# A change to a kernel

A Trainium2 kernel in raw Bass. Each change is traced through the code before it is run; then its result is given, and at the end why.

## The inputs

From the reference program:

~~~python
D_MODEL = 1024
BATCH = 1
SEQ = 2048
DEPTH = 1
DEC_BATCH = 8
DEC_SEQ = 16
PAST_LEN = 4096
CHUNK = 64
POOL_WINDOWS = (2, 4, 8, 16)
POOL_PAST = max(POOL_WINDOWS) - 1
POOL_WIDTH = D_MODEL // 4
POOL_GROUP = POOL_WIDTH // len(POOL_WINDOWS)
CONV_WIDTH = 3 * D_MODEL // 8
CONV_K = 31
SCONV_WIDTH = D_MODEL - POOL_WIDTH - CONV_WIDTH
SCONV_K = 3
MIX_WIDTH = POOL_WIDTH + CONV_WIDTH + SCONV_WIDTH
IN_WIDTH = POOL_WIDTH + 2 * CONV_WIDTH + 3 * SCONV_WIDTH
D_FF = -(-8 * D_MODEL // (3 * 256)) * 256
EPS = 1e-6
kernel_name = 'hybrid_pool_conv_streaming_step'
_drawn_inputs = setup_inputs
def setup_inputs(seed: int = 0) -> dict:
    key = jax.random.key(seed)
    ks = jax.random.split(key, 25)
    f32 = jnp.float32
    def nrm(k, shape, s):
        return jax.random.normal(k, shape, f32) * s
    D = D_MODEL
    return {
        'x_prompt': nrm(ks[0], (BATCH, SEQ, D), 1.0),
        'x_sample': nrm(ks[1], (DEC_BATCH, DEC_SEQ, D), 1.0),
        'c_prompt': nrm(ks[2], (BATCH, D), 1.0),
        'c_sample': nrm(ks[3], (DEC_BATCH, D), 1.0),
        'state_pool': nrm(ks[4], (DEPTH, DEC_BATCH, POOL_PAST, POOL_WIDTH), 1.0),
        'state_conv': nrm(ks[5], (DEPTH, DEC_BATCH, CONV_K - 1, CONV_WIDTH), 0.5),
        'state_sconv': nrm(ks[6], (DEPTH, DEC_BATCH, SCONV_K - 1, SCONV_WIDTH), 1.0),
        'w_ada': nrm(ks[7], (DEPTH, D, 6 * D), 0.5 * D ** -0.5),
        'b_ada': nrm(ks[8], (DEPTH, 6 * D), 0.02),
        'g_pre_mix': 1.0 + nrm(ks[9], (DEPTH, D), 0.05),
        'g_post_mix': 1.0 + nrm(ks[10], (DEPTH, D), 0.05),
        'g_pre_ffn': 1.0 + nrm(ks[11], (DEPTH, D), 0.05),
        'g_post_ffn': 1.0 + nrm(ks[12], (DEPTH, D), 0.05),
        'w_in': nrm(ks[13], (DEPTH, D, IN_WIDTH), D ** -0.5),
        'w_pool': nrm(ks[14], (DEPTH, len(POOL_WINDOWS), POOL_GROUP, POOL_GROUP), POOL_GROUP ** -0.5),
        's_pool': 1.0 + nrm(ks[15], (DEPTH, POOL_WIDTH), 0.05),
        'w_dw': nrm(ks[16], (DEPTH, CONV_K, CONV_WIDTH), CONV_K ** -0.5),
        'b_dw': nrm(ks[17], (DEPTH, CONV_WIDTH), 0.02),
        'ln_g': 1.0 + nrm(ks[18], (DEPTH, CONV_WIDTH), 0.05),
        'ln_b': nrm(ks[19], (DEPTH, CONV_WIDTH), 0.02),
        'w_sc': nrm(ks[20], (DEPTH, SCONV_K, SCONV_WIDTH), SCONV_K ** -0.5),
        'w_out': nrm(ks[21], (DEPTH, MIX_WIDTH, D), MIX_WIDTH ** -0.5),
        'w_gate': nrm(ks[22], (DEPTH, D, D_FF), D ** -0.5),
        'w_up': nrm(ks[23], (DEPTH, D, D_FF), D ** -0.5),
        'w_down': nrm(ks[24], (DEPTH, D_FF, D), D_FF ** -0.5),
    }
def setup_inputs(seed=0):
    import zlib
    import numpy as np
    out = dict(_drawn_inputs(seed))
    spreads = {}
    factors = {'g_post_mix': 3.474,
     'g_pre_ffn': 2.9,
     'g_post_ffn': 4.042,
     's_pool': 7.748,
     'b_dw': 8.0,
     'ln_g': 7.315,
     'ln_b': 37.401}
    for name, (base, spread) in spreads.items():
        noise = np.random.default_rng([zlib.crc32(name.encode()), seed]).standard_normal(out[name].shape)
        drawn = base * np.exp(spread * noise) if base else spread * noise
        out[name] = __import__('jax').numpy.asarray(drawn.astype(out[name].dtype))
    for name, factor in factors.items():
        out[name] = (out[name] * factor).astype(out[name].dtype)
    return out
~~~

## The kernel

This version passes the check below. Parts that the changes do not touch are left out, as marked.

~~~python
from contextlib import ExitStack
import concourse.bass as bass
from concourse import mybir
F32 = mybir.dt.float32
F32R = mybir.dt.float32r
BF16 = mybir.dt.bfloat16
ALU = mybir.AluOpType
ACT = mybir.ActivationFunctionType
P = 128
D = 1024
KD = D // P
T_SAMPLE, T_PROMPT = 128, 2048
SEQS, STEPS = 8, 16
TILES = (T_SAMPLE + T_PROMPT) // P
TB = 3
NT = [2, 3, 3, 3, 3, 3]
NB = len(NT)
# ... lines 18 to 23 left out
ROWS = 1 + SEQS
C_PAD, STRIPS = 32, 4
BIAS = C_PAD * (STRIPS - 1) + ROWS
# ... lines 27 to 35 left out
NF = FF // P
ORDER = [("a", 0), ("g", 0), ("a", 1), ("g", 1), ("a", 2), ("g", 2), ("h", 0), ("c", 0), ("b", 0),
         ("h", 1), ("c", 1), ("b", 1), ("h", 2), ("c", 2), ("b", 2), ("x", 0), ("x", 1)]
NIN = len(ORDER)
# ... lines 40 to 49 left out
EARLY = 6
# ... lines 51 to 58 left out
STREAM = [("in", 0, j_) for j_ in range(NIN)]
# ... lines 60 to 77 left out
    return sum(not whole(i) for i in range(n + 1))
UNIT = {key: n for n, key in enumerate(STREAM)}
NORMS = [("M", 0), ("M", 1), ("F", 0)]
RES = [("mix", 0)]
# ... lines 82 to 97 left out
C_ID, C_EPS, C_NHALF = 0, P, P + TB
C_END = C_NHALF + TB
# ... lines 100 to 106 left out
        self.sem, self.n = sem, 0
# ... lines 108 to 111 left out
def norm(kind, b):
    return NORMS.index((kind, b))
def tiles_before_norm(q):
    return sum(NT[b] for _, b in NORMS[:q])
def by_channel(q):
# ... lines 117 to 124 stand in the diff
    kind, b = RES[r]
    if NT[b] == 2:
        return [0, 1]
    return [2, 0, 1] if kind == "ffn" else [1, 0, 2] if b == NB - 1 else [0, 1, 2]
BY_TILE = [RES.index(("mix", NB - 1)), len(RES) - 1]
def tile_ends(r, i):
    return (NT[NB - 1] - 1) * BY_TILE.index(r) + i + 1
def res_tile(r, t):
    return tiles_before_res(r) + tile_order(r).index(t) + 1
def res_all(r):
    return tiles_before_res(r + 1)
def evac_count(b, j):
    return NIN * b + j + 1
# ... lines 138 to 141 left out
def build(nc, x_all, x_cols, c_all, consts, consts_a, cols, gpost, b_ada, w_ada, w_mix, w_pool, w_gu, w_dn,
# ... lines 143 to 145 left out
    with ctx:
        def sb(name, shape, dt=F32, scope=ctx, align=ALIGN):
            return scope.enter_context(nc.sbuf_tensor(name, shape, dt, align_bytes=align))
        def sem(name):
            return ctx.enter_context(nc.semaphore(name))
        whi = sb("whi", [P, RING, D], F32R, align=OPERAND)
        with ExitStack() as under:
            pre = sb("pre", [P, PRE_END, D], scope=under, align=OPERAND)
        h_hi = sb("h_hi", [P, KD, N], F32R, align=OPERAND)
        h_lo = sb("h_lo", [P, KD, N], F32R, align=OPERAND)
        with ExitStack() as under:
            raw = sb("raw", [P, RING, D], scope=under, align=OPERAND)
        wlo = sb("wlo", [P, RING, D], F32R, align=OPERAND)
# ... lines 159 to 168 left out
        gate1 = sb("gate1", [P, D])
        gate2 = sb("gate2", [P, D])
        gate2_first = sb("gate2_first", [P, D])
# ... lines 172 to 177 stand in the diff
        ssq_m = sb("ssq_m", [P, TB])
        rstd_m = sb("rstd_m", [P, TB])
        w_pl = sb("w_pl", [P, NPOOL, P])
# ... lines 181 to 184 left out
        with ExitStack() as under:
            mod = sb("mod", [MOD_K, 3, D], scope=under)
# ... lines 187 to 192 left out
            c_s = sb("c_s", [P, KD, C_PAD], scope=under)
            gate1_first = sb("gate1_first", [P, D], scope=under)
# ... lines 195 to 201 left out
        ps = ctx.enter_context(nc.psum_tensor("ps", [P, 8, 512], F32))
# ... lines 203 to 238 left out
        w_lo = sem("w_lo")
        w_used = sem("w_used")
        x_ssq = sem("x_ssq")
# ... lines 242 to 247 stand in the diff
        h_lo_ready = sem("h_lo_ready")
        evac_done = sem("evac_done")
        z_ready = sem("z_ready")
# ... lines 251 to 268 left out
        mix_read = sem("mix_read")
# ... lines 270 to 285 left out
        def four_place(f, i):
            if f % 2:
                return (gate1, gate2, gate1_first, gate2_first)[i][:, :]
            return xr[:, i, :] if i < TB else u[:, :, :].rearrange("p j n -> p (j n)")[:, 0:D]
# ... lines 290 to 302 left out
        def y_high(i):
            if Y[i][0] == "g":
                return y_ws[:, Y[i][1], 0:N]
            kind, j = HIGH[Y[i]]
# ... lines 307 to 312 stand in the diff
            if b == 1 and j == NIN - 1:
                return 4
            if b == 0 and j < PARTS0:
                return (4, 5, 7, 2)[j]
            return j % 2
        def t_bank(q, k):
            return k % 2 + (2 if q == norm("F", 0) else 0)
        def ada_bank(g):
            return 2 + g % 2
# ... lines 322 to 328 stand in the diff
            return xt[:, :, :].rearrange("p t d -> p (t d)").rearrange("p (k n) -> p k n", k=KD)[:, k, :]
        def norm_row():
            return ps[:, 0, 0:N]
# ... lines 332 to 335 left out
        def _(sp):
            def source(n):
# ... lines 338 to 340 left out
                if key[0] == "out":
                    return w_mix[NIN + key[2]]
                if key[0] == "gu":
                    return w_gu[2 * key[2] + key[3]]
                return w_dn[key[2]]
            def load(*key):
                n = UNIT[key]
                if n >= RING:
                    sp.wait_ge(w_used, n - RING + 1)
# ... lines 350 to 352 left out
            def load_x(b):
                for t in range(NT[b]):
                    sp.dma_start(xt[:, t, :], x_v[:, T0[b] + t, :]).then_inc(x_landed, 16)
            def load_res(src, b):
                for t in range(NT[b]):
                    sp.dma_start(xr[:, t, :], src[:, T0[b] + t, :]).then_inc(res_landed, 16)
            def store(dst, kind, b):
                sp.wait_ge(res_tiles, res_all(RES.index((kind, b))))
                sp.dma_start(dst[:, T0[b]:T0[b] + NT[b], :], xr[:, 0:NT[b], :]).then_inc(stored, 16)
            def wait_stored(kind, b):
                sp.wait_ge(stored, 16 * (RES.index((kind, b)) + 1))
# ... lines 364 to 367 left out
            for i in range(STRIPS):
                sp.dma_start(pre[:, PRE_PLACE[i // STRIPS] + i % STRIPS, :], w_ada[i]).then_inc(pre_landed[0], 16)
            sp.dma_start(mod[BIAS:MOD_K, :, :], b_ada[:, 0:3]).then_inc(bias_landed[0], 16)
            sp.dma_start(con_a[:, :], consts_a).then_inc(const_landed, 16)
            for i in range(STRIPS, PRE):
# ... lines 373 to 375 left out
                sp.dma_start(pre[:, PRE_PLACE[i // STRIPS] + i % STRIPS, :], w_ada[i]).then_inc(pre_landed[i // STRIPS], 16)
            def load_four(f):
                if f >= 2:
                    sp.wait_ge(four_used, f - 1)
                for i in range(STRIPS):
                    sp.dma_start(four_place(f, i), w_ada[STRIPS * FOURS[f] + i]).then_inc(four_landed[f], 16)
            for j in range(PARTS0, NIN):
# ... lines 383 to 391 left out
                if j == 8:
                    sp.wait_ge(t_full, KD)
# ... lines 394 to 408 left out
                    load_four(4)
            load_four(5)
            load_four(6)
# ... lines 412 to 417 stand in the diff
            def load_gate(i):
                sp.wait_ge(gates_stored, 16 * (i + 1))
                sp.dma_start((gate1, gate2)[i][:, :], gates[i, 0:1, :].to_broadcast([P, D])).then_inc(gate_landed[i], 16)
                for q in range(SEQS):
                    sp.dma_start((gate1_first, gate2_first)[i][q * STEPS:(q + 1) * STEPS, :],
                                 gates[i, q + 1:q + 2, :].to_broadcast([STEPS, D])).then_inc(gate_landed[i], 16)
            def store_states(last):
# ... lines 425 to 429 left out
                for src, dst in (((xa[:, :, n:n + PAST], o_pool_p), (u[:, :, n:n + HIST], o_conv_p),
# ... lines 431 to 433 left out
                    sp.dma_start(dst, src).then_inc(states_stored, 16)
            for c in range(NB):
                for k in range(NMIX):
                    load("out", c, k)
                    if c == 0 and k == 1:
                        sp.wait_ge(four_used, len(FOURS))
                        for i, dst in enumerate((gate1, gate2)):
                            sp.dma_start(dst[0:ROWS, :], gpost[i:i + 1, :].to_broadcast([ROWS, D])).then_inc(gpost_landed, 16)
# ... lines 442 to 444 left out
                if c + 1 < NB:
                    for j in range(0 if c else EARLY, NIN):
# ... lines 447 to 449 left out
                        if c == 0 and j == NIN - 3:
                            store_gate(1)
                        if c == 0 and j == NIN - 1:
                            load_gate(1)
                        if c == 0 and j == EARLY + 2:
                            store_states(False)
                        if j == 12:
# ... lines 457 to 464 stand in the diff
                        if c == NB - 1 and k == 11:
# ... lines 466 to 478 stand in the diff
                    if m == 7 and c:
                        store(y_v, "ffn", c - 1)
                    if m == 9:
                        if c:
# ... lines 483 to 489 stand in the diff
                        else:
                            load_res(*((x_v, c + 1) if c + 1 < NB else (x1_v, c)))
                    if m == 17 and c + 2 < NB:
                        sp.wait_ge(x_ssq, tiles_before_norm(norm("M", c + 2) + 1))
# ... lines 494 to 498 left out
            r = RES.index(("ffn", NB - 1))
            for t in tile_order(r)[:-1]:
                sp.wait_ge(res_tiles, res_tile(r, t))
# ... lines 502 to 505 left out
            sp.wait_ge(res_tiles, res_tile(r, t))
            sp.dma_start(y_v[:, T0[NB - 1] + t, 512:D], xr[:, t, 512:D]).then_inc(stored, 16)
            sp.wait_ge(states_stored, 16 * 6)
            sp.wait_ge(stored, 16 * (len(RES) + NT[NB - 1]))
        @block.tensor
        def _(pe):
# ... lines 512 to 515 left out
            def ada_group(g):
                if g >= 2:
                    pe.wait_ge(ada_read, g - 1)
                pe.wait_ge(pre_landed[g], 16 * STRIPS)
# ... lines 520 to 526 left out
            def ada_units(f):
                q = FOURS[f]
                g, k0 = STRIPS * q // KD, STRIPS * q % KD
                if f == 0:
                    pe.wait_ge(evac_done, evac_count(0, PARTS0 - 1))
                if k0 == 0:
                    pe.wait_ge(ada_read, max(GROUPS, PART_READ[g] - 2))
                pe.wait_ge(four_landed[f], 16 * STRIPS)
# ... lines 535 to 553 left out
            def gate_rows(i):
# ... lines 555 to 558 left out
                    pe.wait_ge(mod_ready, 2 * GROUPS + 2)
                for h in range(2):
                    last = mm(ps[0:ROWS, 6 + h, :], con_a[0:MOD_K, E_FOLD:E_FOLD + ROWS],
                              mod[:, PART_ROW[(2, 5)[i]], 512 * h:512 * h + 512], True, True)
# ... lines 563 to 569 stand in the diff
                if k >= ahead:
                    pe.wait_ge(t_read, KD * q + k - ahead + 1)
                for t in range(NT[NORMS[q][1]]):
                    last = nc.tensor.transpose(ps[:, t_bank(q, k), t * P:(t + 1) * P], xt[:, t, k * P:(k + 1) * P], ident)
                last.then_inc(t_full, 1)
            def norm_rows(q):
                pe.wait_ge(x_rstd, q + 1)
                for t in range(NT[NORMS[q][1]]):
                    last = mm(norm_row()[:, t * P:(t + 1) * P], rstd_x[:, t:t + 1].to_broadcast([P, P]), ident, True, True)
                last.then_inc(rows_full, 1)
            def by_columns(n, out, q, w, wait_h, free=False):
                s = n % RING
                w_h, w_l = chan(whi[:, s, :]), chan(wlo[:, s, :])
                for k in range(KD):
                    if wait_h:
                        pe.wait_ge(h_lo_ready, KD * q + k + 1)
# ... lines 586 to 590 left out
                last.then_inc(w_used, 1)
            def project_whole(j):
                pe.wait_ge(evac_done, evac_count(0, j - 2))
                first_unit(j, range(KD))
            def first_unit(j, ks):
# ... lines 596 to 599 left out
                for k in ks:
                    if j < PARTS0:
                        pe.wait_ge(t_read, k + 1)
                    last = mm(ps[:, in_bank(0, j), 0:NT[0] * P], chan(raw[:, n % RING, :])[:, k, :], h_first[:, k, :], k == 0, k == KD - 1)
                if ks[-1] == KD - 1:
                    last.then_inc(w_used, 1)
            def project(b, j):
                n, q, w = UNIT["in", b, j], norm("M", b), NT[b] * P
                if in_bank(b, j) == 4:
                    pe.wait_ge(mix_read, res_all(0))
                elif b == 0 and j < PARTS0 + 2:
                    pe.wait_ge(t_read, KD)
                elif j >= 2:
                    pe.wait_ge(evac_done, evac_count(b, j - 2))
                elif b == 1:
                    pe.wait_ge(t_read, KD * (q + 1))
# ... lines 616 to 619 left out
            def by_rows(r, tiles, units, before=None):
                for t in tiles:
                    for n, high, low, first, end, parts, count in units:
# ... lines 623 to 633 left out
                        if t == tiles[-1]:
                            last.then_inc(w_used, 1)
                        elif end and r in BY_TILE:
                            last.then_inc(tile_done, 1)
            def mix_out(c, k):
                n, r = UNIT["out", c, k], RES.index(("mix", c))
                def before(t):
                    if r and t < NT[RES[r - 1][1]]:
                        pe.wait_ge(mix_read, res_tile(r - 1, t))
# ... lines 643 to 652 left out
            def down(b, ks):
                r, units = RES.index(("ffn", b)), []
                for k in ks:
                    at = NF * b + k
                    units.append((UNIT["dn", b, k], g_hi[:, at % G_RING, :], g_lo[:, at % G_RING, :], k == 0, k == NF - 1,
                                  g_lo_ready, at + 1))
                def before(t):
                    if t < NT[RES[r - 1][1]] and sum_bank(r - 1, t) == sum_bank(r, t):
                        pe.wait_ge(mix_read, res_tile(r - 1, t))
                    if t == TB - 1:
# ... lines 663 to 665 left out
            def gate_up(b, m):
                q, w = norm("F", b), NT[b] * P
                for i in range(2):
                    n = UNIT["gu", b, m, i]
                    if m >= 2:
# ... lines 671 to 678 stand in the diff
                    by_columns(n, ps[:, gu_bank(m, i), 0:w], q, w, m == 0 and i == 0)
            def statistics(b, i):
                w = NT[b] * P
# ... lines 682 to 688 left out
                elif b:
# ... lines 690 to 693 left out
                elif i == 2:
# ... lines 695 to 745 left out
            pe.wait_ge(evac_done, evac_count(0, NIN - 1))
# ... lines 747 to 764 left out
            for c in range(NB):
                for k in range(NMIX):
                    mix_out(c, k)
                    if 0 < c < NB - 1:
                        if k == 0:
                            pe.wait_ge(silu_ready, ff_count(c - 1, NF - 2))
                            pe.wait_ge(g_ready, ff_count(c - 1, NF - 2))
                            norm_rows(norm("M", c + 1))
                if c + 1 < NB:
                    for j in range(0 if c else EARLY, NIN):
# ... lines 775 to 778 left out
                        if c == 0:
                            for ch in F_AFTER.get(j, ()):
                                transposes(norm("F", 0), ch)
# ... lines 782 to 792 stand in the diff
                        for i in range(3):
                            statistics(c + 1, i)
                    if c + 1 < NB and m == STATS_AT[c] + VAR_BEHIND[c]:
# ... lines 796 to 801 left out
        def _(act):
# ... lines 803 to 807 left out
            def ahead(*key):
                n = UNIT[key] + LEAD
                if n < TOTAL and not whole(n):
                    high(n)
            def x_square(q, t, i=None):
                kind, b = NORMS[q]
                if by_channel(q):
                    if t == 0:
                        act.wait_ge(sq_landed, 16 * sum(NT[2:b + 1]))
                    src = xr[:, t, :]
                elif kind == "M":
                    if t == 0:
                        act.wait_ge(x_landed, 16 * (loads_before_norm(q) + NT[b]))
                    src = xt[:, t, :]
                else:
                    act.wait_ge(res_tiles, res_tile(RES.index(("mix", b)), t))
                    src = xr[:, t, :]
# ... lines 825 to 829 left out
            def x_normalise(q, t):
                kind, b = NORMS[q]
                if t == 0:
                    act.wait_ge(x_rstd, q + 1)
                    if kind == "F":
                        act.wait_ge(h_lo_ready, KD * q)
                src = xt if kind == "M" else xr
                i = nc.scalar.activation(xt[:, t, :], src[:, t, :], ACT.Copy, scale=rstd_x[:, t:t + 1])
                if t == NT[b] - 1:
                    i.then_inc(xn_ready, 1)
            def mix_squares(kind, b):
# ... lines 841 to 843 left out
                for i, t in enumerate(tile_order(r)):
                    if r in BY_TILE and i < NT[b] - 1:
                        act.wait_ge(tile_done, tile_ends(r, i))
                    else:
                        act.wait_ge(w_used, UNIT[("out", b, NMIX - 1) if kind == "mix" else ("dn", b, NF - 1)] + 1)
                    if tiles_before_res(r) + i:
                        act.wait_ge(mix_ssq, tiles_before_res(r) + i)
                    nc.scalar.activation(junk[:, :], bank_pair(sum_bank(r, t)), ACT.Square, scale=D ** -0.5,
                                         accum_out=ssq_m[:, t:t + 1]).then_inc(mix_ssq, 1)
            def modulate(q, k):
                kind, b = NORMS[q]
                ph, w, c0 = int(kind == "F"), NT[b] * P, P if b == 0 else 0
                if q == 0:
                    act.wait_ge(mod_ready, 2 * (k // 2) + 2)
                elif k == 0:
                    act.wait_ge(mod_ready, 2 * GROUPS + 2 * ph)
# ... lines 860 to 865 stand in the diff
                        act.wait_ge(h_lo_ready, KD * q + k - 1)
                    src = ps[:, t_bank(q, k), c0:w]
                if b == 0:
                    act.wait_ge(sample_mod, KD * ph + k + 1)
                nc.scalar.activation(h_float(q, k)[:, c0:w], src, ACT.Identity,
                                     scale=shsc[:, 2 * ph + 1, k, 0:1], bias=shsc[:, 2 * ph, k, 0:1])\
                    .then_inc(t_read, 1)
            def h_split(q, k):
                w = NT[NORMS[q][1]] * P
                act.wait_ge(t_read, KD * q + k + 1)
                if q == 0:
# ... lines 877 to 882 stand in the diff
                w = NT[b] * P
                act.wait_ge(w_used, UNIT["in", b, j] + 1)
                src = ps[:, in_bank(b, j), 0:w]
                if kind != "x":
                    dst = early[:, j, :] if b == 1 and j < EARLY else pslot(kind, c)[:, 0:w]
                    i = nc.scalar.activation(dst, src, ACT.Sigmoid if kind == "g" else ACT.Copy)
                elif b == 0:
                    act.wait_ge(state_landed, 48)
                    own.step(nc.scalar.activation(
                        xa_s[:, c, :, PAST:], src[:, 0:P].rearrange("p (s t) -> p s t", s=SEQS), ACT.Copy))
                    i = nc.scalar.activation(xa[:, c, PAST:PAST + w - P], src[:, P:], ACT.Copy)
                else:
                    i = nc.scalar.activation(xa[:, c, PAST:PAST + w], src, ACT.Copy)
                i.then_inc(evac_done, 1)
# ... lines 897 to 945 left out
            def hidden_high(b, k):
                at = NF * b + k
                act.wait_ge(g_ready, at + 1)
                if at >= G_RING:
                    b0, k0 = divmod(at - G_RING, NF)
                    act.wait_ge(w_used, UNIT["dn", b0, k0] + 1)
# ... lines 952 to 959 left out
            def group_out(g):
                act.wait_ge(pre_used, g + 1)
                src = ps[0:BIAS, ada_bank(g), :].rearrange("p (i n) -> p i n", i=2)
                nc.scalar.activation(mod[0:BIAS, 0:2, 2 * P * g:2 * P * (g + 1)], src, ACT.Copy).then_inc(ada_read, 1)
            def ada_out(g):
                act.wait_ge(four_used, FOURS.index(2 * g + 1) + 1)
# ... lines 966 to 1023 left out
            for c in range(NB):
# ... lines 1025 to 1032 left out
                if c + 1 < NB:
                    j0 = 0 if c else EARLY
                    for j in range(j0, NIN):
# ... lines 1036 to 1045 left out
                        if j == j0 + 3:
                            for t in range(NT[c]):
                                x_square(norm("F", c), t)
                        if j == j0 + 5:
                            for t in range(NT[c]):
                                x_normalise(norm("F", c), t)
                        if c and j >= NIN - 2:
                            hidden_high(c - 1, j - (NIN - 2))
                if c:
                    if c + 1 == NB:
                        mix_squares("mix", c)
                    for k in range(NF):
                        ahead("dn", c - 1, k)
                        if k + 2 < NF and (k or c < NB - 1):
                            hidden_high(c - 1, k + 2)
                        if c + 1 == NB and k == 2:
                            for i, t in enumerate(tile_order(RES.index(("mix", c)))):
                                x_square(norm("F", c), t, i)
                        if c + 1 == NB and k == 4:
                            for t in range(NT[c]):
                                x_normalise(norm("F", c), t)
                        ch = (k - 6) // 2
                        if k >= 6 and k % 2 == 0 and ch < KD:
                            modulate(norm("F", c), ch)
                            h_split(norm("F", c), ch)
                for m in range(NF):
                    if c and m == 0:
                        mix_squares("ffn", c - 1)
                    for i in range(2):
                        ahead("gu", c, m, i)
                    if c + 1 < NB and m == STATS_AT[c] + VAR_BEHIND[c] - 1:
                        sum_split(c + 1, 3)
                    act.wait_ge(w_used, UNIT["gu", c, m, 0] + 1)
# ... lines 1079 to 1083 left out
                    if c + 2 < NB and m == 12:
                        for t in range(NT[c + 2]):
                            x_square(norm("M", c + 2), t)
# ... lines 1087 to 1160 left out
        def _(dve):
# ... lines 1162 to 1177 left out
            def columns(i, bank, ks):
                n = len(ks)
                dve.wait_ge(cols_full, ks[0] // 2 + 1 if i == 0 else GROUPS + 1)
                src = ps[:, bank, 0:2 * n * ROWS].rearrange("p (i k r) -> p i k r", i=2, r=ROWS)
                at, g0 = slice(ks[0], ks[0] + n), (Q_G1, Q_G2)[i] + ks[0]
                nc.vector.tensor_copy(shsc[:, 2 * i, at, :], src[:, 0, :, :]).then_inc(mod_ready, 1)
# ... lines 1184 to 1189 left out
            def modulate_samples(q, k):
                ph = int(NORMS[q][0] == "F")
                if k % 2 == 0 if q == 0 else k == 0:
                    dve.wait_ge(mod_ready, 2 * GROUPS + 2 if ph else k + 2)
                dve.wait_ge(t_full, KD * q + k + 1)
                if ph:
                    dve.wait_ge(states_stored, 48)
                dst = seqs(h_float(q, k)[:, 0:P])
                after(own.step(tt(dst, seqs(ps[:, t_bank(q, k), 0:P]),
                                  shsc[:, 2 * ph + 1, k, 1:ROWS].unsqueeze(2).to_broadcast([P, SEQS, STEPS]), ALU.mult)))
                tt(dst, dst, shsc[:, 2 * ph, k, 1:ROWS].unsqueeze(2).to_broadcast([P, SEQS, STEPS]), ALU.add)\
                    .then_inc(sample_mod, 1)
            def scale(q, k):
                b = NORMS[q][1]
                if k == 0:
                    dve.wait_ge(cols_landed, 16 * (b - 1))
# ... lines 1206 to 1211 stand in the diff
                tt(h_lo[:, k, 0:w], h_float(q, k)[:, 0:w], h_hi[:, k, 0:w].bitcast(F32), ALU.subtract)\
                    .then_inc(h_lo_ready, 1)
            def hidden_low(b, k):
# ... lines 1215 to 1218 left out
            def weigh(kind, b, i):
                r = RES.index((kind, b))
                t = tile_order(r)[i]
                if i == 0:
                    c = b if kind == "mix" else b + 1
# ... lines 1224 to 1230 stand in the diff
                if b == 0 and i == 0:
                    dve.wait_ge(gate_landed[int(kind == "ffn")], 16 * (1 + SEQS))
                tt(xt[:, t, :], bank_pair(sum_bank(r, t)), by[:, :], ALU.mult).then_inc(mix_read, 1)
            def join(kind, b, i):
                r = RES.index((kind, b))
# ... lines 1236 to 1238 left out
                if i < 2 or r == len(RES) - 1:
                    dve.wait_ge(mix_rstd, 2 * r + 1 + i)
                dve.wait_ge(mix_read, res_tile(r, t))
                if r == len(RES) - 1 and i == NT[b] - 1:
                    stt(xr[:, t, 0:512], xt[:, t, 0:512], rstd_m[:, t:t + 1], xr[:, t, 0:512], ALU.mult, ALU.add)\
                        .then_inc(last_half, 1)
                    stt(xr[:, t, 512:D], xt[:, t, 512:D], rstd_m[:, t:t + 1], xr[:, t, 512:D], ALU.mult, ALU.add)\
                        .then_inc(res_tiles, 1)
                else:
                    stt(xr[:, t, :], xt[:, t, :], rstd_m[:, t:t + 1], xr[:, t, :], ALU.mult, ALU.add)\
# ... lines 1249 to 1254 left out
            def mixing(b):
                first = b == 0
                c0 = P if first else 0
# ... lines 1258 to 1274 left out
                def glu(j):
                    dve.wait_ge(evac_done, evac_count(b, ORDER.index(("g", j))))
# ... lines 1277 to 1287 left out
                def tap(j, k, at):
# ... lines 1289 to 1291 left out
                    elif k == TAPS - 1:
                        z = tokens("a", j)
                        if b == 1:
                            dve.wait_ge(w_used, UNIT["out", 0, NMIX - 1] + 1)
# ... lines 1296 to 1306 left out
                def short_conv(j):
                    dve.wait_ge(evac_done, evac_count(b, ORDER.index(("b", j))))
# ... lines 1309 to 1346 left out
                def pooling(c):
                    dve.wait_ge(evac_done, evac_count(b, ORDER.index(("x", c))))
# ... lines 1349 to 1433 left out
            def sum_z(b):
                dve.wait_ge(z_ready, NCONV * (b + 1))
                dve.wait_ge(evac_done, evac_count(b, NIN - 1))
# ... lines 1437 to 1513 left out
            for c in range(NB):
                for k in range(NMIX):
# ... lines 1516 to 1518 left out
                    if 0 < c < NB - 1:
                        if k == 0:
                            scale(norm("M", c + 1), 0)
                            scale(norm("M", c + 1), 1)
                        for ch in CHUNKS_AFTER.get(k, []):
                            if ch + 2 < KD:
                                scale(norm("M", c + 1), ch + 2)
                            h_rest(norm("M", c + 1), ch)
                    elif c and k >= NMIX - G_RING:
# ... lines 1528 to 1530 left out
                if c + 1 < NB:
                    j0 = 0 if c else EARLY
                    for j in range(j0, NIN):
# ... lines 1534 to 1539 stand in the diff
                            for ch in F_AFTER.get(j, ()):
                                modulate_samples(norm("F", 0), ch)
                        if c == 0 and j == NIN - 1:
                            for ch in range(KD):
                                h_rest(norm("F", 0), ch)
                        first, count = IN_PROJ[c + 1]
                        if j >= first and j != j0 + 1:
                            advance(mixer, count)
                        if c and j >= NIN - 2:
                            hidden_low(c - 1, j - (NIN - 2))
                if c:
                    if c + 1 == NB:
                        for i in range(NT[c]):
                            weigh("mix", c, i)
                    for k in range(NF):
                        ahead("dn", c - 1, k)
                        if k + 2 < NF and (k or c < NB - 1):
# ... lines 1557 to 1562 stand in the diff
                        if c + 1 < NB:
                            advance(mixer, IN_DOWN)
                for m in range(NF):
                    if c and m == 0:
                        residual("ffn", c - 1)
                    for i in range(2):
                        ahead("gu", c, m, i)
                    if c + 1 < NB:
# ... lines 1571 to 1573 left out
                        elif m == s - 2:
                            finish(mixer)
                            sum_z(c + 1)
                        elif m == s - 1:
                            sum_rest(c + 1, 2)
                        elif m == s + 1:
                            centre(c + 1)
                            y_rest(c + 1, 0, NY1)
                        elif m == s + 2:
# ... lines 1583 to 1593 left out
                    dve.wait_ge(w_used, UNIT["gu", c, m, 1] + 1)
# ... lines 1595 to 1605 left out
def kernel(x_prompt, x_sample, c_prompt, c_sample, state_pool, state_conv, state_sconv,
# ... lines 1607 to 1614 left out
    def channel_cols(a):
        n, ch = a.shape
# ... lines 1617 to 1638 left out
    def stationary_units(w):
        return w.reshape(KD, P, -1, P).transpose(2, 1, 0, 3).reshape(-1, P, D)
    wi = stationary_units(np.asarray(w_in)[0])
    w_mix = np.concatenate([np.stack([wi[COL0[kind] // P + j] for kind, j in ORDER]),
                            np.asarray(w_out)[0].reshape(NMIX, P, D)[[Y_ROW[kind] + j for kind, j in Y]]])
    w_gu = np.stack([stationary_units(np.asarray(w_gate)[0]), stationary_units(np.asarray(w_up)[0])], axis=1)\
        .reshape(2 * NF, P, D)
    w_dn = np.asarray(w_down)[0].reshape(NF, P, D)
    wa = np.asarray(w_ada)[0].reshape(KD, P, 6, D).transpose(2, 0, 1, 3)
    wa_groups = wa[:2].reshape(2, KD, P, GROUPS, 2, P).transpose(3, 0, 4, 2, 1, 5).reshape(PRE, P, D)
    wa = np.concatenate([wa_groups, wa[2:].reshape(4 * KD, P, D)])
    def state_cols(a):
        bb, rows, ch = a.shape
        a = a.transpose(2, 0, 1).reshape(ch // P, P, bb, rows).transpose(1, 0, 2, 3)
        return np.concatenate([a, np.zeros((P, ch // P, bb, STEPS), a.dtype)], axis=3)
    ins = dict(x_all=x_all, x_cols=x_cols, c_all=c_all, consts=consts, consts_a=consts_a, cols=cols, gpost=gpost,
               b_ada=np.asarray(b_ada).reshape(1, 6, D), w_ada=wa, w_mix=w_mix, w_pool=np.asarray(w_pool)[0], w_gu=w_gu, w_dn=w_dn,
               st_pool=state_cols(np.asarray(state_pool)[0]), st_conv=state_cols(np.asarray(state_conv)[0]),
               st_sconv=state_cols(np.asarray(state_sconv)[0]))
# ... lines 1658 to 1664 stand in the diff
    aps.append(nc.dram_tensor("x1_all", (TILES * P, D), F32, kind="Internal").ap())
    aps.append(nc.dram_tensor("gates", (2, ROWS, D), F32, kind="Internal").ap())
    build(nc, *aps)
    r = run_bass_kernel_spmd(nc, [{f"in_{k}": v for k, v in ins.items()}], core_ids=[0]).results[0]
# ... lines 1669 to 1672 left out
    return (c(y[T_SAMPLE:].reshape(1, T_PROMPT, D)), c(y[:T_SAMPLE].reshape(SEQS, STEPS, D)),
            state_rows(r["out_o_pool_p"], 1), state_rows(r["out_o_conv_p"], 1), state_rows(r["out_o_sconv_p"], 1),
            *(state_rows(r["out_" + n][..., STEPS:], SEQS) for n in ("o_pool_s", "o_conv_s", "o_sconv_s")))
~~~

## The check

Each version is built for the chip and then run in the instruction-level simulator with its race detector on. The run must end, and the outputs must be finite and agree with the reference within bounds. A version can fail by a data race, a semaphore race, a deadlock, NaN or inf, wrong values, a read of memory that it has not written, or a refusal by the build. The simulator fills memory that was never written with NaN and refuses most reads of bytes that still belong to an earlier tile.

## Change 1, to the kernel above

~~~diff
--- before.py
+++ after.py
@@ -117,8 +117,14 @@
     return NORMS[q][0] == "M" and NORMS[q][1] >= 2
 def loads_before_norm(q):
     return sum(NT[b] for kind, b in NORMS[:q] if kind == "M" and b < 2)
+def turned(q):
+    return NORMS[q][0] == "F" and NORMS[q][1] >= 1
+def normalised(q):
+    return sum(not by_channel(i) for i in range(q))
 def transposed(q):
-    return sum(not by_channel(i) for i in range(q))
+    return sum(not by_channel(i) and not turned(i) for i in range(q))
+def turned_tiles(q):
+    return sum(NT[NORMS[i][1]] for i in range(q) if turned(i))
 def tiles_before_res(r):
     return sum(NT[b] for _, b in RES[:r])
 def tile_order(r):
@@ -172,6 +178,7 @@
         h_f = sb("h_f", [P, 2, N])
         xt = sb("xt", [P, TB, D])
         xr = sb("xr", [P, TB, D])
+        turn = sb("turn", [P, TB, D])
         junk = sb("junk", [P, D], BF16)
         ssq_x = sb("ssq_x", [P, TB])
         rstd_x = sb("rstd_x", [P, TB])
@@ -242,6 +249,8 @@
         x_rstd = sem("x_rstd")
         xn_ready = sem("xn_ready")
         t_full = sem("t_full")
+        turn_full = sem("turn_full")
+        turn_landed = sem("turn_landed")
         t_read = sem("t_read")
         sample_mod = sem("sample_mod")
         h_hi_ready = sem("h_hi_ready")
@@ -307,6 +316,8 @@
             return y_pr[:, SLOT[kind] + j, :]
         def sum_bank(r, t):
             return 0 if r == RES.index(("mix", NB - 1)) and t == 0 else 2 + 2 * t
+        def strips(ap, s):
+            return ap[C_PAD * s:C_PAD * (s + 1)]
         def bank_pair(bank):
             return ps[:, bank:bank + 2, :].rearrange("p a n -> p (a n)")
         def in_bank(b, j):
@@ -322,7 +333,7 @@
         def h_float(q, k):
             if NORMS[q][1] == 0:
                 return (h_wait if q else h_first)[:, k, :]
-            if by_channel(q):
+            if by_channel(q) or turned(q):
                 return x_chunk(k)
             return h_f[:, k % 2, :]
         def x_chunk(k):
@@ -412,6 +423,16 @@
             sp.wait_ge(cols_full, GROUPS + 1)
             sp.dma_start(mod[BIAS:MOD_K, 0:1, :], b_ada[:, 5:6]).then_inc(bias_landed[2], 16)
             load_four(7)
+            def turn_back(b):
+                q = norm("F", b)
+                for t in range(NT[b]):
+                    sp.wait_ge(turn_full, turned_tiles(q) + t + 1)
+                    for a in range(STRIPS):
+                        for s in range(STRIPS):
+                            src = strips(turn[:, t, :], a).rearrange("p (k m) -> p k m", k=KD)[:, :, C_PAD * s:C_PAD * (s + 1)]
+                            n0 = t * P + C_PAD * a
+                            dst = strips(xt[:, :, :].rearrange("p t d -> p (t d)").rearrange("p (k n) -> p k n", k=KD), s)
+                            sp.dma_start(dst[:, :, n0:n0 + C_PAD], src).then_inc(turn_landed, 16)
             def store_gate(i):
                 sp.wait_ge(gates_made, i + 1)
                 sp.dma_start(gates[i], (gate1, gate2)[i][0:ROWS, :]).then_inc(gates_stored, 16)
@@ -457,8 +478,10 @@
                             store(x1_v, "mix", c)
                         if j == 15 and c:
                             wait_stored("mix", c)
-                            sp.wait_ge(xn_ready, transposed(norm("F", c) + 1))
+                            sp.wait_ge(xn_ready, normalised(norm("F", c) + 1))
                             load_res(x1_v, c - 1)
+                        if j == 16 and c:
+                            turn_back(c)
                 if c:
                     for k in range(NF):
                         load("dn", c - 1, k)
@@ -466,13 +489,17 @@
                             store(x1_v, "mix", c)
                         if c == NB - 1 and k == 14:
                             wait_stored("mix", c)
-                            sp.wait_ge(xn_ready, transposed(norm("F", c) + 1))
+                            sp.wait_ge(xn_ready, normalised(norm("F", c) + 1))
                             load_res(x1_v, c - 1)
+                            turn_back(c)
                 for m in range(NF):
                     for i in range(2):
                         load("gu", c, m, i)
                     if m == 4 and c + 2 < NB:
-                        sp.wait_ge(t_full, KD * transposed(norm("F", c) + 1))
+                        if turned(norm("F", c)):
+                            sp.wait_ge(h_lo_ready, KD * (norm("F", c) + 1))
+                        else:
+                            sp.wait_ge(t_full, KD * transposed(norm("F", c) + 1))
                         if c:
                             sp.wait_ge(res_tiles, res_all(RES.index(("ffn", c - 1))))
                         sp.dma_start(xt[:, :, :].rearrange("p t d -> p (t d)"), x_cols[c]).then_inc(cols_landed, 16)
@@ -483,7 +510,7 @@
                             wait_stored("ffn", c - 1)
                         else:
                             wait_stored("mix", 0)
-                            sp.wait_ge(xn_ready, transposed(norm("F", 0) + 1))
+                            sp.wait_ge(xn_ready, normalised(norm("F", 0) + 1))
                         if c + 2 < NB:
                             for t in range(NT[c + 2]):
                                 sp.dma_start(xr[:, t, :], x_v[:, T0[c + 2] + t, :]).then_inc(sq_landed, 16)
@@ -563,7 +590,7 @@
                 last.then_inc(gates_full, 1)
             def transposes(q, k):
                 if k == 0:
-                    pe.wait_ge(xn_ready, transposed(q + 1))
+                    pe.wait_ge(xn_ready, normalised(q + 1))
                 if q == norm("F", 0) and k < 2:
                     pe.wait_ge(mix_read, res_all(0))
                 ahead = 2
@@ -671,8 +698,10 @@
                         pe.wait_ge(g_ready if i else silu_ready, ff_count(b, m - 2))
                     elif m == 0 and b == 0:
                         pe.wait_ge(evac_done, evac_count(1, NIN - 2))
+                    elif m == 0 and b + 1 < NB:
+                        pe.wait_ge(evac_done, evac_count(b + 1, NIN - 2 + i))
                     elif m == 0:
-                        pe.wait_ge(t_read, KD * q + KD - 1 + i)
+                        pe.wait_ge(mix_read, res_tile(RES.index(("mix", b)), 0))
                     elif i == 0:
                         pe.wait_ge(mix_read, res_tile(RES.index(("ffn", b - 1)), NT[b - 1] - 1) if b else res_all(0))
                     wait_split(n)
@@ -782,11 +811,6 @@
                 if c:
                     for k in range(NF):
                         down(c - 1, [k])
-                        ch = (k - 6) // 2
-                        if k >= 6 and k % 2 == 0 and ch < KD:
-                            if ch == 0 and c + 1 < NB:
-                                pe.wait_ge(evac_done, evac_count(c + 1, NIN - 1))
-                            transposes(norm("F", c), ch)
                 for m in range(NF):
                     if c + 1 < NB and m == STATS_AT[c]:
                         pe.wait_ge(mix_read, res_all(RES.index(("ffn", c - 1)) if c else 0))
@@ -860,6 +884,9 @@
                 if by_channel(q):
                     act.wait_ge(x_scaled, KD * (b - 2) + k + 1)
                     src = x_chunk(k)[:, c0:w]
+                elif turned(q):
+                    act.wait_ge(turn_landed, 16 * STRIPS * STRIPS * turned_tiles(q + 1))
+                    src = x_chunk(k)[:, c0:w]
                 else:
                     act.wait_ge(t_full, KD * transposed(q) + k + 1)
                     if q and q != norm("F", 0):
@@ -877,6 +904,9 @@
                     act.wait_ge(pre_used, 3)
                 if q == norm("F", 0):
                     act.wait_ge(*((h_free, k + 1) if k < KD - 1 else (w_used, UNIT["in", 1, NIN - 1] + 1)))
+                if turned(q):
+                    b = NORMS[q][1]
+                    act.wait_ge(w_used, UNIT[("in", b + 1, NIN - 1) if b + 1 < NB else ("gu", b - 1, NF - 1, 1)] + 1)
                 nc.scalar.activation(h_hi[:, k, 0:w], h_float(q, k)[:, 0:w], ACT.Copy).then_inc(h_hi_ready, 1)
             def evacuate(b, j):
                 kind, c = ORDER[j]
@@ -1206,6 +1236,12 @@
                     dve.wait_ge(rows_full, b - 1)
                 w = NT[b] * P
                 tt(x_chunk(k)[:, 0:w], x_chunk(k)[:, 0:w], norm_row()[:, 0:w], ALU.mult).then_inc(x_scaled, 1)
+            def turn_tile(b, t):
+                q = norm("F", b)
+                dve.wait_ge(xn_ready, normalised(q + 1))
+                if t == 0:
+                    dve.wait_ge(turn_landed, 16 * STRIPS * STRIPS * turned_tiles(q))
+                nc.vector.transpose(turn[:, t, :], xt[:, t, :]).then_inc(turn_full, 1)
             def h_rest(q, k):
                 w = NT[NORMS[q][1]] * P
                 dve.wait_ge(h_hi_ready, KD * q + k + 1)
@@ -1224,7 +1260,7 @@
                     if kind == "mix":
                         dve.wait_ge(h_lo_ready, KD * norm("F", c))
                     else:
-                        dve.wait_ge(t_full, KD * transposed(norm("F", c) + 1 if c < NB else len(NORMS)))
+                        dve.wait_ge(h_lo_ready, KD * (norm("F", c) + 1 if c < NB else len(NORMS)))
                 dve.wait_ge(mix_ssq, tiles_before_res(r) + i + 1)
                 by = (gate1_first if kind == "mix" else gate2_first) if b == 0 and t == 0 else \
                     (gate1 if kind == "mix" else gate2)
@@ -1534,6 +1570,8 @@
                         ahead("in", c + 1, j)
                         if j == j0 + 1:
                             residual("mix", c)
+                        if c and j0 + 7 <= j < j0 + 7 + NT[c]:
+                            turn_tile(c, j - j0 - 7)
                         if c == 0 and j == j0 + 2:
                             gate(1)
                         if c == 0:
@@ -1557,6 +1595,8 @@
                             hidden_low(c - 1, k + 2)
                         if c + 1 == NB and k < NT[c]:
                             join("mix", c, k)
+                        if c + 1 == NB and 5 <= k < 5 + NT[c]:
+                            turn_tile(c, k - 5)
                         ch = (k - 6) // 2
                         if k >= 6 and k % 2 == 0 and ch < KD:
                             h_rest(norm("F", c), ch)
@@ -1658,7 +1698,7 @@
     outs = dict(y_all=(TILES * P, D), o_pool_p=(P, NPOOL, PAST), o_conv_p=(P, NCONV, HIST),
                 o_sconv_p=(P, NSC, SHIST), o_pool_s=(P, NPOOL, SEQS, PAST + STEPS),
                 o_conv_s=(P, NCONV, SEQS, HIST + STEPS), o_sconv_s=(P, NSC, SEQS, SHIST + STEPS))
-    nc = bacc.Bacc("TRN2", target_bir_lowering=False, num_devices=1)
+    nc = bacc.Bacc("TRN2", target_bir_lowering=False, num_devices=1, dynamic_dma_scratch_size=1024)
     ins = {k: c(v) for k, v in ins.items()}
     aps = [nc.dram_tensor(f"in_{k}", v.shape, F32, kind="ExternalInput").ap() for k, v in ins.items()]
     aps += [nc.dram_tensor(f"out_{k}", s, F32, kind="ExternalOutput").ap() for k, s in outs.items()]
~~~

### Trace

1. The diff, hunk by hunk.
- Helpers: `turned(q)` (F norms, b >= 1), `normalised` (the old `transposed`), a narrower `transposed`, `turned_tiles`.
- New SBUF tensor `turn` [P, TB, D] fp32; new semaphores `turn_full`, `turn_landed`; helper `strips`.
- `h_float` returns `x_chunk(k)` (a view of `xt`) for turned norms.
- SP `turn_back(b)`: 16 SBUF-to-SBUF DMAs per tile, `turn` to `xt`, each +16 on `turn_landed`; called at j == 16, or at k == 14 for the last block.
- `xn_ready` waits renamed to `normalised`; the `x_cols` load waits on `h_lo_ready`.
- PE: `gate_up` m == 0 waits change; the F transposes in the down loop are removed, with their `evac_done` wait.
- ACT: `modulate` waits on `turn_landed`; `h_split` waits on `w_used`.
- DVE: `turn_tile` (`nc.vector.transpose` of `xt` into `turn`); `weigh` for ffn waits on `h_lo_ready`.
- `dynamic_dma_scratch_size=1024`.

2. Space. `turn` takes 3 × 1024 × 4 = 12288 bytes per partition. The Trainium skill's page "SBUF — State Buffer" gives a 16 KiB descriptor scratch for GpSimd-issued DMAs. If the new argument cuts it to 1024 bytes, 15360 bytes come free, which covers 12288. Every printed DMA is issued from SP. The total cannot be formed because several allocations are left out.

3. The transpose and the data mapping. The Trainium skill's page "VectorE: DVE Perf Modes" says the DVE transposes 32×32 blocks independently, SBUF to SBUF; both operands here are SBUF, start at partition 0, and 1024 divides by 32. So `turn[32a+i, t, 128k+32s+j] = xt[32a+j, t, 128k+32s+i]`. The DMA for (a, s) copies that element to partition 32s+i, column k·384 + t·128 + 32a + j. That is channel 128k+32s+i, token 32a+j of tile t, the layout of `x_chunk(k)`. Later dims stay inside a partition. `turn[:, t, :]` is written before `turn_full` rises, and SP waits `turned_tiles(q) + t + 1` before reading it. The mapping is right.

4. Does `turn_back` write `xt` bytes that a later `turn_tile` still reads? `xt` flattened is 3072 floats per partition; tile t of the token layout is [1024t, 1024t+1024). The destination view has n = 3072/8 = 384. For c = 1 (`turned_tiles` = 0):
- t = 0: SP passes at `turn_full` >= 1 and writes columns k·384 + [0, 128): 0, 384, 768, 1152, 1536, 1920, 2304, 2688 onward.
- k = 3, 4, 5 land at 1152–1279, 1536–1663, 1920–2047, inside `xt[:, 1, :]`.
- k = 6, 7 land at 2304–2431 and 2688–2815, inside `xt[:, 2, :]`.
- t = 1: passes at `turn_full` >= 2; k = 5 lands at 2048–2175, k = 6 at 2432, k = 7 at 2816, all inside `xt[:, 2, :]`.
DVE reads `xt[:, 1, :]` at j = 8 and `xt[:, 2, :]` at j = 9 (`j0 + 7 <= j < j0 + 7 + NT[c]`). The wait inside `turn_back` covers only tile t. Another wait has to close the overlap.

5. What else has SP waited on before j == 16? At j == 15: `wait_stored("mix", c)` and `xn_ready`. The store follows `res_tiles`, raised by `residual("mix", c)` at DVE j = 1. `xn_ready` is raised by ACT at j0 + 5. Both lie before DVE's j = 8.
The remaining candidate is `load`: `sp.wait_ge(w_used, n - RING + 1)`. Before j == 16's call SP has loaded unit ("in", c+1, 16), so PE has finished unit j = 16 − RING. PE's `by_columns` works on `whi`/`wlo` slots; DVE's `ahead("in", c + 1, j)` comes first in each trip, and the ACT twin acts on `UNIT[key] + LEAD`. If PE waits on DVE's low split of a unit, finishing unit j = 16 − RING implies DVE issued the `ahead` of trip 16 − RING − LEAD. `turn_tile(c, 2)` sits in trip 9 after that trip's `ahead`, so trip 10 is needed: RING + LEAD <= 6. RING, LEAD, `wait_split` and the DVE `ahead` are left out.

6. Even with that chain, issue order is not completion. The split at trip 10 incrementing `w_lo` is a later DVE instruction than the transpose; the Trainium skill's page "PSUM — Partial Sum Buffer" calls the VectorE queue strict FIFO. No printed line makes SP wait on `turn_full` >= 2 or 3 before the t = 0 DMAs. A read-then-overwrite ordered through a later instruction of an in-order engine may be accepted as ordered; so the outcome turns on the unseen sum RING + LEAD.

7. The last block, c = 5. DVE turns tiles at k = 5, 6, 7, each after that trip's `ahead("dn", ...)`. SP calls `turn_back` at k == 14, having waited for PE to finish dn unit 14 − RING, which implies DVE's trip 14 − RING − LEAD. Trip 8 is needed: again RING + LEAD <= 6. A deadlock question appears here too: ACT runs `modulate(F, 0)` at k = 6 and blocks on `turn_landed` >= 256·`turned_tiles(q + 1)`. SP reaches `turn_back` only after `load("dn", 4, 14)`, which needs PE to finish dn unit 14 − RING. PE needs ACT's `high` of that unit and `g_lo_ready` for it. Before blocking, ACT has issued `ahead` up to unit 6 + LEAD and `hidden_high(c - 1, 8)`. So PE can finish at most dn unit 8, and SP needs 14 − RING <= 8, that is RING >= 6, and 14 − RING <= 6 + LEAD, that is RING + LEAD >= 8.

8. Steps 5 to 7 meet. Three ring tensors `whi`, `raw`, `wlo` cost 4 KiB × RING each; `raw` follows `h_hi`, `h_lo` (24 KiB). With RING = 6 they take 72 KiB, possible but large beside `xt`, `xr`, gates and the rest. If RING < 6, ACT at k = 6 waits on DMAs that SP issues after a load that waits on PE, which waits on `hidden_high(4, 9)` or later, queued on ACT behind `modulate`. DVE is stuck the same way: `h_rest(F, 0)` at k = 6 waits on `h_hi_ready`. That is a cycle on every schedule. If RING >= 6 and RING + LEAD >= 8, the cycle opens, but then step 5's condition fails and the overlap on `xt` is unordered. No value satisfies both.

9. For c = 1..4 no such cycle: `turn_back` at j == 16 precedes the dn loads, and `turn_full` is raised at DVE j = 7..9.

10. Removed waits. `evac_done` for banks 0/1 moves into `gate_up`: i = 0 waits `evac_count(b+1, 15)`, i = 1 waits 16. `in_bank` gives j = 15 bank 1 and j = 16 bank 0; `gu_bank` is left out. The `h_hi` overwrite was guarded through `t_full`; `h_split` now waits `w_used` past ("in", b+1, 16). `weigh` writes `xt` only after `h_lo_ready` covers all `h_rest` reads. `turn` reuse is closed by the t == 0 wait on `turn_landed`. The `turn_landed` waits are full totals.

11. Weighing. A pass needs RING + LEAD <= 6 and RING >= 6 with RING + LEAD >= 8 at once, so a pass is not expected. With a small ring (RING + LEAD <= 6) blocks 1 to 4 are ordered through the weight chain and the run reaches block 5 and hangs at ACT's `turn_landed` wait. With RING + LEAD > 6 the `xt` overlap in block 1 is met first as a data race, whether or not the hang follows. The SBUF budget and `PARTS0` banks (four entries) suggest a ring near 4 with a lead of 1 to 3, close to the boundary. The printed lines give no direct wait from the tile-0 DMAs to the transposes of tiles 1 and 2, and this comes in block 1, ahead of the block-5 cycle. The chain of step 5 holds for sums up to 6, which a ring of 4 and lead of 2 meets. The forecast is the hang in the last block, with the race as the close alternative.

Verdict before the run: it deadlocks (chance of passing: 5 in 100).

### Result

The version failed with a data race.

~~~text
RaceCondition: Single-core race (core 0)
WRITE(xt) without proper synchronization with prior op READ(xt) which is DVE instruction #546, but this WRITE is only synchronized with DVE instructions through #541. The current op is SDMA packets on HWDGE queue of SP (qSPDynamicHW) engines 0,1,2,3,4,5,6,7,8,9,10,11,12,13,14,15 (#216 on engine 0).
Prior Instruction I-19212 : DVE StreamTranspose wait:S[xn_ready]>=4 out=[dt.float32@turn_set+1024:[[3072, 128], [1, 1024]]] in=[dt.float32@xt_set+1024:[[3072, 128], [1, 1024]]]  update:S[turn_full]++1
Current Instruction I-406 :  SP DMACopy wait:S[turn_full]>=1 out=[dt.float32@xt_set:[[3072, 32], [384, 8], [1, 32]]] in=[dt.float32@turn_set:[[3072, 32], [128, 8], [1, 32]]] queue=qSPDynamicHW mode=Copy oob_is_err=True cce_op=AluOpType.bypass single_packet=False ant_dge_precooked=False  update:S[turn_landed]+=16
~~~

## Trying a fix

Step 4 found it: I-406, released by `turn_full>=1`, writes `xt`, while I-19212, DVE #546, reads tile 1 at `xt_set+1024`; coverage ends at #541. All tiles must be turned first. In the last block the third turn sits at k == 7, behind `h_rest` at k == 6.

~~~diff
--- before.py
+++ after.py
@@ -426,6 +426,6 @@
             def turn_back(b):
                 q = norm("F", b)
+                sp.wait_ge(turn_full, turned_tiles(q + 1))
                 for t in range(NT[b]):
-                    sp.wait_ge(turn_full, turned_tiles(q) + t + 1)
                     for a in range(STRIPS):
                         for s in range(STRIPS):
@@ -488,9 +488,9 @@
                         if c == NB - 1 and k == 11:
                             store(x1_v, "mix", c)
+                            turn_back(c)
                         if c == NB - 1 and k == 14:
                             wait_stored("mix", c)
                             sp.wait_ge(xn_ready, normalised(norm("F", c) + 1))
                             load_res(x1_v, c - 1)
-                            turn_back(c)
                 for m in range(NF):
                     for i in range(2):
@@ -1596,6 +1596,7 @@
                         if c + 1 == NB and k < NT[c]:
                             join("mix", c, k)
-                        if c + 1 == NB and 5 <= k < 5 + NT[c]:
-                            turn_tile(c, k - 5)
+                        if c + 1 == NB and k == 5:
+                            for t in range(NT[c]):
+                                turn_tile(c, t)
                         ch = (k - 6) // 2
                         if k >= 6 and k % 2 == 0 and ch < KD:
~~~

The wait now covers every transpose before any DMA overwrites `xt`. Turning all three tiles at k == 5 breaks the cycle `h_rest`, `modulate`, `turn_landed`, third turn. `turn_back` at k == 11 likely needs RING >= 3 and LEAD <= 6, against RING >= 6 at k == 14. Those values are left out, as are several PSUM guards around the removed PE transposes, so another fault may show; a pass is somewhat likelier than not. Chance of passing: 66 in 100.

The patched version passed the check.

The run confirms the three hunks together, though the patched version was not run on a chip. The patch cures the overlap by ordering every tile's transpose before the block's first DMA. No run tested the k == 5 and k == 11 hunks alone; the RING and LEAD bounds behind the latter rest on left-out lines.

## Why change 1 failed

The rule comes from the code: the channel view of `xt` spreads every tile over all three token tiles, so no DMA may start before every transpose of its block. The original transposed into PSUM, and its `x_cols` load waited for all `t_full` counts.

A chip is exposed too: DMA engines wait on no semaphore once the DMA is issued, so tile 1 can be overwritten before it is read (not run).

Second rule, from the printed order: an in-order engine must issue everything of its own that a full-count wait needs before it blocks on that wait's result.

The trace in hindsight. Step 4 found the overlap with correct columns, and step 6 wrote "No printed line makes SP wait on `turn_full` >= 2 or 3". Step 11 then ranked it second: "The chain of step 5 holds for sums up to 6, which a ring of 4 and lead of 2 meets." RING, LEAD and `wait_split` are left out, so an unseen chain was allowed to close a printed gap. The message shows that it stopped short even of tile 1.

Step 7 missed the cycle that needs no ring size. It put the turns at k = 5, 6, 7, and step 8 put "`h_rest(F, 0)` at k = 6" on the same engine; neither noted that the third turn comes after the blocked instruction. So step 8's "the cycle opens" for a large ring is false. The failing version stopped at the race, so that hang was never seen; the patched version removes its cause.

Step 8 also counted "Three ring tensors" at 72 KiB. `raw` is allocated under `with ExitStack() as under:`, which closes before `wlo`, so the two likely share bytes: 48 KiB at RING = 6.

To carry over. When DMAs write a transposed layout back into the buffer that per-tile transposes still read, map each DMA's destination columns onto the tile boundaries and check that the waits before it cover every tile it touches. An ordering that rests on unseen ring depths cannot be counted on to close such an overlap. Then check that each engine issues its own share of what a full-count wait needs before it blocks on what follows that wait.
